# A change to a kernel

A Trainium2 kernel in raw Bass. Each change is traced through the code before it is run; then its result is given, and at the end why.

## The inputs

From the reference program:

~~~python
D_MODEL = 1024
BATCH = 1
SEQ = 256
DEPTH = 2
MEM_LEN = 256
POOL_WIDTH = D_MODEL // 2
POOL_GROUPS = 4
POOL_WINDOWS = (2, 4, 8, 16)
POOL_GROUP_IN = POOL_WIDTH // POOL_GROUPS
POOL_GROUP_OUT = D_MODEL // POOL_GROUPS
CONV_WIDTH = D_MODEL // 2
CONV_KERNEL = 31
IN_COLS = POOL_WIDTH + 2 * CONV_WIDTH + 2 * D_MODEL
N_XHEADS = 4
XHEAD_DIM = D_MODEL // N_XHEADS
D_FF = 2816
N_EXPERTS = 8
TOP_K = 2
N_DENSE = (DEPTH + 1) // 2
N_MOE = DEPTH // 2
EPS = 1e-6
kernel_name = "hybrid_pool_conformer_xattn_moe_trunk"
_drawn_inputs = setup_inputs
def setup_inputs(seed: int = 0) -> dict:
    key = jax.random.key(seed)
    ks = iter(jax.random.split(key, 32))
    f32 = jnp.float32
    def w(shape, fan_in):
        return jax.random.normal(next(ks), shape, f32) * (fan_in ** -0.5)
    def gain(shape):
        return 1.0 + 0.01 * jax.random.normal(next(ks), shape, f32)
    def bias(shape):
        return 0.01 * jax.random.normal(next(ks), shape, f32)
    return {
        "x": jax.random.normal(next(ks), (BATCH, SEQ, D_MODEL), f32),
        "mem": jax.random.normal(next(ks), (BATCH, MEM_LEN, D_MODEL), f32),
        "g_mix": gain((DEPTH, D_MODEL)),
        "w_in": w((DEPTH, D_MODEL, IN_COLS), D_MODEL),
        "w_pool": w((DEPTH, POOL_GROUPS, POOL_GROUP_IN, POOL_GROUP_OUT), POOL_GROUP_IN),
        "pool_scale": 1.0 + 0.02 * jax.random.normal(next(ks), (DEPTH, D_MODEL), f32),
        "w_dw": w((DEPTH, CONV_KERNEL, 1, CONV_WIDTH), CONV_KERNEL),
        "b_dw": bias((DEPTH, CONV_WIDTH)),
        "conv_ln_g": gain((DEPTH, CONV_WIDTH)),
        "conv_ln_b": bias((DEPTH, CONV_WIDTH)),
        "w_conv_out": w((DEPTH, CONV_WIDTH, D_MODEL), CONV_WIDTH),
        "w_mix_out": w((DEPTH, D_MODEL, D_MODEL), D_MODEL),
        "g_xattn": gain((DEPTH, D_MODEL)),
        "g_mem": gain((DEPTH, D_MODEL)),
        "w_xq": w((DEPTH, D_MODEL, D_MODEL), D_MODEL),
        "w_xkv": w((DEPTH, D_MODEL, 2 * D_MODEL), D_MODEL),
        "w_xo": w((DEPTH, D_MODEL, D_MODEL), D_MODEL),
        "g_ffn": gain((DEPTH, D_MODEL)),
        "w_ffn_gu": w((N_DENSE, D_MODEL, 2 * D_FF), D_MODEL),
        "w_ffn_down": w((N_DENSE, D_FF, D_MODEL), D_FF),
        "w_router": w((N_MOE, D_MODEL, N_EXPERTS), D_MODEL),
        "b_router": bias((N_MOE, N_EXPERTS)),
        "w_moe_gu": w((N_MOE, N_EXPERTS, D_MODEL, 2 * D_FF), D_MODEL),
        "w_moe_down": w((N_MOE, N_EXPERTS, D_FF, D_MODEL), D_FF),
        "g_final": gain((D_MODEL,)),
    }
def setup_inputs(seed=0):
    import zlib
    import numpy as np
    out = dict(_drawn_inputs(seed))
    spreads = {}
    factors = {'g_mix': 3.067,
     'conv_ln_g': 6.317,
     'conv_ln_b': 4.026,
     'g_xattn': 8.0,
     'g_mem': 8.0,
     'g_final': 185.002,
     'g_ffn': 8.0,
     'b_router': 64.0}
    for name, (base, spread) in spreads.items():
        noise = np.random.default_rng([zlib.crc32(name.encode()), seed]).standard_normal(out[name].shape)
        drawn = base * np.exp(spread * noise) if base else spread * noise
        out[name] = jnp.asarray(drawn.astype(out[name].dtype))
    for name, factor in factors.items():
        out[name] = (out[name] * factor).astype(out[name].dtype)
    return out
~~~

## The kernel

This version passes the check below. Parts that the changes do not touch are left out, as marked.

~~~python
import math
from contextlib import ExitStack
import concourse.bass as bass
from concourse import mybir
F32 = mybir.dt.float32
F32R = mybir.dt.float32r
I32 = mybir.dt.int32
ALU = mybir.AluOpType
ACT = mybir.ActivationFunctionType
X_AXIS = mybir.AxisListType.X
P = 128
EPS = 1e-6
UNIT = 2048
# ... lines 14 to 19 stand in the diff
        self.of = {}
        self.before = {}
        self.last = [None] * 8
    def add(self, label, bank):
        self.used[bank] += 1
        assert label not in self.of, label
        self.of[label] = (bank, self.used[bank])
        self.before[label], self.last[bank] = self.last[bank], label
def stream_plan(depth, n_blocks):
    units = []
    for L in range(depth):
# ... lines 31 to 63 left out
def trunk(nc, x, mem, g_mix, w_in, w_pool, pool_scale, w_dw, b_dw, conv_ln_g, conv_ln_b, w_conv_out,
          w_mix_out, g_xattn, g_mem, w_xq, w_xkv, w_xo, g_ffn, w_ffn_gu, w_ffn_down, w_router,
          b_router, w_moe_gu, w_moe_down, g_final, out):
    DEPTH, D = g_mix.shape
    S = x.shape[1]
    KC = D // P
    NT = S // P
    CW = w_dw.shape[3]
    CC = CW // P
    TAPS = w_dw.shape[1]
# ... lines 74 to 81 left out
    NE = w_moe_gu.shape[1]
    VROWS = 4 * DEPTH * KC + DEPTH * KC + 3 * DEPTH * CC
    assert (D, S, CW, DEPTH, NE) == (1024, 256, 512, 2, 8) and NB * FB == FF and VROWS <= P
    units = stream_plan(DEPTH, NB)
    NA = len(units)
    index = {u: n for n, u in enumerate(units)}
    MW = [1024, 1024, 512, 256]
    MB = len(MW)
# ... lines 90 to 98 left out
    plan = BankPlan()
    plan.add(("vec",), 0)
    def norm_id(kind, L):
        return {"mix": (0, 4), "mem": (1, 1), "xattn": (2, 5), "ffn": (3, 6), "final": (7, 7)}[kind][L]
    def plan_norm(kind, L, at=(4, 5, 6, 7), pieces=range(4)):
# ... lines 104 to 109 stand in the diff
            plan.add((kind, L, j), 2 * j + (kind == "b"))
# ... lines 111 to 122 left out
        elif kind in ("mix", "xo") and j % 2 == 0:
# ... lines 124 to 137 left out
        if (kind, j) == ("v", 1):
# ... lines 139 to 148 stand in the diff
        if (kind, j) == ("v", 3):
# ... lines 150 to 153 left out
        if kind == "gu" and j % 2 == 1:
            plan.add(("hT", L, j // 2), 2)
            if j == 1:
                for t in range(NT):
                    for n in range(2):
# ... lines 159 to 169 stand in the diff
    per = BankPlan()
# ... lines 171 to 192 left out
    with ExitStack() as ctx:
        def sb(name, shape, dt=F32):
            return ctx.enter_context(nc.sbuf_tensor(name, shape, dt))
        def sem(name):
            return ctx.enter_context(nc.semaphore(name))
        bank = [ctx.enter_context(nc.psum_tensor(f"bank{b}", [P, 512], F32)) for b in range(8)]
        bank_full = [sem(f"bank_full{b}") for b in range(8)]
# ... lines 200 to 229 left out
        WH = sb("WH", [P, HL, UNIT], F32R)
        WL = sb("WL", [P, HL, UNIT], F32R)
        xs = sb("xs", [P, NT, D])
        xn = sb("xn", [P, NT, D])
        def share(*users):
            made = []
            for tensors in users:
                with ExitStack() as scope:
                    made += [scope.enter_context(nc.sbuf_tensor(n, s, d)) for n, s, d in tensors]
            names, size = "_".join(t[0] for t in users[0]), max(
# ... lines 240 to 248 stand in the diff
            [("yh", [P, 2, D // 2], F32R), ("yl", [P, 2, D // 2], F32R)])
        hTh, hTl, fin_gain = share([("hTh", [P, 2, S], F32R), ("hTl", [P, 2, S], F32R)],
                                   [("fin_gain", [P, KC, P], F32)])
        XH = sb("XH", [P, KC, S], F32R)
# ... lines 253 to 266 stand in the diff
        PT = XH[:, 0:NT, P:2 * P]
        ident = sb("ident", [P, P])
        upper = sb("upper", [P, P])
        ones = sb("ones", [P, P])
        iota = sb("iota", [P, P])
        vec = sb("vec", [P, VROWS + DEPTH * TAPS * CC])
# ... lines 273 to 275 left out
        mhalf = sb("mhalf", [P, NT])
# ... lines 277 to 291 stand in the diff
        ebase = sb("ebase", [P, NE])
# ... lines 293 to 300 left out
        cnts = sb("cnts", [P, 4])
        n_it = sb("n_it", [1, 1], I32)
        smx = sb("smx", [P, 3, 8])
        GC = {"mix": 0, "xattn": DEPTH * KC, "mem": 2 * DEPTH * KC, "ffn": 3 * DEPTH * KC}
# ... lines 305 to 308 left out
        def gcol(kind, L, c):
            return vec[:, GC[kind] + L * KC + c:GC[kind] + L * KC + c + 1]
# ... lines 311 to 318 left out
        mem_in_s, rows_in, router_in, grow_in, gfin_in = (sem(n) for n in (
            "mem_landed", "rows_in", "router_in", "grow_in", "gfin_in"))
        c_id0, c_id, c_one, c_iota, c_cnt0, c_cnt, c_pad, vec_ready = (sem(n) for n in (
            "const_zeroed", "const_ident", "const_ones", "const_iota", "count_iota", "count_ready",
            "pads_zero", "vec_ready"))
        c_half = sem("const_minus_half")
        sq_done, var_ready, rstd_ready, xn_ready, ht_hi, ht_lo = (sem(n) for n in (
            "sq_done", "var_ready", "rstd_ready", "xn_ready", "ht_hi", "ht_lo"))
# ... lines 327 to 333 left out
        zc_ready, z_ready, z_hi, z_lo, x_add, kT_ready, v_ready, qT_ready = (sem(n) for n in (
            "zc_ready", "z_ready", "z_hi", "z_lo", "x_add", "kT_ready", "v_ready", "qT_ready"))
# ... lines 336 to 354 stand in the diff
            b, k = plan.of[label]
            return bank_full[b], k
# ... lines 357 to 364 left out
        def bk(label):
            return bank[plan.of[label][0]]
        def mbk(label):
            return bank[per.of[label][0]]
# ... lines 369 to 410 left out
        XN = {("mix", 0): 0, ("mem", 0): 1, ("mix", 1): 2, ("ffn", 1): 3}
        def xadd(L, stage, i):
            return 12 * L + {"mix": 0, "xo": 4, "ffn": 8}[stage] + i + 1
        def read(label):
            kind, *r = label
            if kind == "vec":
                return vec_ready, 1
# ... lines 418 to 427 stand in the diff
            if kind in ("mix", "xo", "ffn"):
                return x_add, xadd(L, kind, 2 * r[1] + r[2] if kind != "ffn" else 2 * r[2] + r[1])
            return {
                "a": lambda j: (cu_ready, 2 * L + j + 1),
                "b": lambda j: (sig_b, 2 * L + j + 1),
                "pin": lambda j: (pu_ready, 2 * L + j + 1),
                "gate": lambda j: (gate_ready, 8 * L + j + 1),
                "wpool": lambda b: (zp_ready, 8 * L + 2 * b + 2),
                "k": lambda j: (kT_ready, 4 * L + j + 1),
                "mean": lambda: (cen_ready, L + 1),
                "var": lambda: (cvar, L + 1),
                "cout": lambda b: (zc_ready, 4 * L + b + 1),
                "v": lambda m, t: (v_ready, 4 * L + 2 * m + t + 1),
                "q": lambda j: (qT_ready, 4 * L + j + 1),
                "score": lambda b: (p_exp, 8 * L + 2 * b + 2),
                "pT": lambda h: (pT_ready, 4 * L + h + 1),
                "pv": lambda h: (o_lo, 4 * L + h + 1),
                "gu": lambda b, t: (h_ready, 2 * b + t + 1),
                "hT": lambda b: (hT_lo, b + 1),
            }[kind](*r[1:])
# ... lines 448 to 489 left out
        def gathered(b):
            return bank[GATHER_BANK[b]][:, :].rearrange("p (c s) -> p c s", c=2)[:, :, 0:P]
# ... lines 492 to 584 left out
        for n, (kind, L, j) in enumerate(units):
# ... lines 586 to 589 left out
        for i, (kind, b, q) in enumerate(moe):
# ... lines 591 to 593 left out
        def _(pool):
# ... lines 595 to 610 left out
            for c, w in enumerate(WINDOWS):
                g.tensor_scalar(m16[:, c, :], m16[:, c, :], float(w), None, ALU.min).then_inc(c_cnt0, 1)
            g.iota(ebase[:, :], pattern=[[P, NE]], base=-1, channel_multiplier=0,
# ... lines 614 to 619 stand in the diff
                g.tensor_tensor(rs[:, N, :], vv[:, N, :], mhalf[:, :], ALU.pow).then_inc(rstd_ready, 1)
# ... lines 621 to 672 left out
            def link(ins):
# ... lines 674 to 680 stand in the diff
            link(g.tensor_tensor(COM, COM, slot1, ALU.add))
# ... lines 682 to 721 left out
        def _(act):
# ... lines 723 to 750 left out
            def x_squares(kind, L, stage, m):
                squares(norm_id(kind, L), xs, BY_HALF[2 * m:2 * m + 2],
                        lambda i, t: (x_add, xadd(L, stage, 2 * m + i)))
# ... lines 754 to 769 left out
            for n, (kind, L, j) in enumerate(units):
# ... lines 771 to 831 left out
                if kind == "cout":
                    for b in (2 * j, 2 * j + 1):
# ... lines 834 to 836 left out
                        a.activation(XH[:, 2 * b:2 * b + 2, :], gates[:, 8 + 2 * b:10 + 2 * b, :],
                                     ACT.Copy).then_inc(z_hi, 1)
# ... lines 839 to 849 stand in the diff
                    a.activation(qT[:, 2 * j:2 * j + 2, :],
                                 bk(("q", L, j))[:, :].rearrange("p (c s) -> p c s", c=2),
                                 ACT.Copy).then_inc(qT_ready, 1)
                if (kind, j) == ("q", 3):
                    act.wait_ge(rq_ready, L + 1)
                    for b in range(4):
                        act.wait_ge(nmx_ready, 4 * L + b + 1)
                        for h in range(2):
                            i = 2 * b + h
                            a.activation(prob[:, i, :], bk(("score", L, b))[:, h * S:h * S + S], ACT.Exp,
                                         bias=smx[:, 1, i:i + 1], scale=rq[:, b // 2:b // 2 + 1],
# ... lines 861 to 868 stand in the diff
                        act.wait_ge(*full(("pT", L, h)))
                        a.activation(pT[:, 2 * h:2 * h + 2, :],
                                     bk(("pT", L, h))[:, :].rearrange("p (c s) -> p c s", c=2),
                                     ACT.Copy).then_inc(pT_ready, 1)
                    for h in range(NH):
                        act.wait_ge(*full(("pv", L, h)))
                        a.activation(XH[:, 2 * h:2 * h + 2, :],
# ... lines 876 to 893 stand in the diff
                        act.wait_ge(*full(("gu", L, j // 2, t)))
# ... lines 895 to 902 left out
                if kind == "down" and j < NB - 1:
                    act.wait_ge(*full(("hT", L, j + 1)))
                    a.activation(hTh[:, :, :], bk(("hT", L, j + 1))[:, :].rearrange("p (c s) -> p c s", c=2),
                                 ACT.Copy).then_inc(hT_hi, 1)
                if kind == "down" and j == NB - 1:
                    squares(norm_id("mix", 1), xs, BY_TILE,
                            lambda i, t: (x_add, xadd(0, "ffn", 2 * t + i % 2)))
# ... lines 910 to 916 stand in the diff
            act.wait_ge(nit_ready, 1)
# ... lines 918 to 984 left out
        def _(dve):
# ... lines 986 to 988 left out
            def lo(n):
                dve.wait_ge(hi_ready, n + 1)
                s = raw[n % RING_A] if n < NA else raw[(n - NA) % RING_M]
                w = width(n)
                v.tensor_tensor(WL[:, n % HL, 0:w], s[:, 0:w], WH[:, n % HL, 0:w].bitcast(F32),
                                ALU.subtract).then_inc(lo_ready, 1)
            def norm_var(N):
                dve.wait_ge(sq_done, 4 * N + 4)
                v.scalar_tensor_tensor(vv[:, N, :], ss[:, N, :, 0], EPS, ss[:, N, :, 1], ALU.add,
                                       ALU.add).then_inc(var_ready, 1)
# ... lines 999 to 1049 left out
            for n, (kind, L, j) in enumerate(units):
# ... lines 1051 to 1157 left out
                if (kind, j) == ("v", 3):
                    for h in range(NH):
                        dve.wait_ge(o_hi, 4 * L + h + 1)
                        v.tensor_tensor(XL[:, 2 * h:2 * h + 2, :],
                                        bk(("pv", L, h))[:, :].rearrange("p (c s) -> p c s", c=2),
# ... lines 1163 to 1190 stand in the diff
                        dve.wait_ge(silu_done, 2 * b + t + 1)
# ... lines 1192 to 1214 left out
            def link(ins):
# ... lines 1216 to 1262 stand in the diff
            link(v.tensor_reduce(cnts[:, 0:1], bk(("count",))[:, 0:NE], X_AXIS, ALU.max))
# ... lines 1264 to 1281 stand in the diff
                def lo_m(i):
# ... lines 1283 to 1371 left out
        def _(pe):
            te = nc.tensor
            def claim(label):
                if plan.before[label]:
                    pe.wait_ge(*read(plan.before[label]))
                return bank[plan.of[label][0]]
            def done(ins, label):
                ins.then_inc(bank_full[plan.of[label][0]], 1)
            def mm3(out, ah, al, bh, bl, start, stop, shared=False):
                te.matmul(out, ah, bh, start=start, stop=False, skip_group_check=shared)
                te.matmul(out, ah, bl, start=False, stop=False, skip_group_check=shared)
                return te.matmul(out, al, bh, start=False, stop=stop, skip_group_check=shared)
# ... lines 1384 to 1399 left out
            def x_T(kind, L, stage, m):
                N, pieces = norm_id(kind, L), (2 * m, 2 * m + 1)
                ps = {b: claim(("norm", N, b)) for b in pieces}
                for t in range(NT):
                    pe.wait_ge(x_add, xadd(L, stage, 2 * m + t))
                    for b in pieces:
                        for c in range(2):
                            k = 2 * b + c
                            ins = te.transpose(ps[b][:, c * S + t * P:c * S + t * P + P],
                                               xs[:, t, k * P:k * P + P], ident[:, :])
                        if t == NT - 1:
                            done(ins, ("norm", N, b))
# ... lines 1412 to 1470 left out
            for n, (kind, L, j) in enumerate(units):
# ... lines 1472 to 1515 left out
                elif kind == "q":
# ... lines 1517 to 1525 left out
                    elif j > 1:
                        for c in range(2):
# ... lines 1528 to 1534 stand in the diff
                    wh, wl = split(n)
# ... lines 1536 to 1593 left out
                if (kind, j) == ("v", 3):
# ... lines 1595 to 1604 left out
                    for h in range(NH):
                        pe.wait_ge(pT_ready, 4 * L + h + 1)
                        ps = claim(("pv", L, h))
                        for dd in range(2):
                            for mc in range(2):
                                ins = te.matmul(ps[:, dd * S:dd * S + S],
# ... lines 1611 to 1634 stand in the diff
            done(te.matmul(ps[:, NE:2 * NE], upper[:, :], SEL[:, 1, :], start=False, stop=True), ("rank",))
# ... lines 1636 to 1660 stand in the diff
                back = prev is None
                prev = prev or per.last[per.of[label][0]]
                if not (back and prev[0] == "rowsT"):
                    pe.wait_ge(*mread(prev, back, turn))
# ... lines 1665 to 1671 stand in the diff
                        ps = claim_m(("hT", b, h), turn)
# ... lines 1673 to 1676 left out
                def rows_m(b):
                    pe.wait_ge(xg_in, upto(turn, 16, 16))
                    ps = claim_m(("rowsT", b), turn)
                    for c in range(4):
                        ins = te.transpose(ps[:, c * P:c * P + P], xg[:, (4 * b + c) * P:(4 * b + c) * P + P],
# ... lines 1682 to 1690 stand in the diff
                    pe.wait_ge(lo_ready, upto(turn, NM, NA + i + 1))
# ... lines 1692 to 1707 left out
                    elif kind == "gu":
                        fw, ks = MW[b], KC * 128 // MW[b]
                        if q == 0:
                            claim_m(("g", b, 0), turn)
                            if fw == 512:
# ... lines 1713 to 1726 stand in the diff
                            ins.then_inc(unit_used, 1)
# ... lines 1728 to 1741 stand in the diff
                            ins.then_inc(unit_used, 1)
                    if kind in ("g", "gu") and q == 0 and b:
                        hT_m(b - 1)
                    if (kind, b, q) == ("down", MB - 2, 0):
# ... lines 1746 to 1752 left out
                        else:
# ... lines 1754 to 1760 stand in the diff
            pe.wait_ge(PT_ready, 1)
# ... lines 1762 to 1787 left out
~~~

## The check

Each version is built for the chip and then run in the instruction-level simulator with its race detector on. The run must end, and the outputs must be finite and agree with the reference within bounds. A version can fail by a data race, a semaphore race, a deadlock, NaN or inf, wrong values, a read of memory that it has not written, or a refusal by the build. The simulator fills memory that was never written with NaN and refuses most reads of bytes that still belong to an earlier tile.

## Change 1, to the kernel above

~~~diff
--- before.py
+++ after.py
@@ -14,6 +14,7 @@
 RING_A = 4
 RING_M = 11
 HL = 3
+WARM = 6
 class BankPlan:
     def __init__(self):
         self.used = [0] * 8
@@ -104,6 +105,7 @@
         for b in pieces:
             plan.add(("norm", norm_id(kind, L), b), at[b])
     V_BANK, COUT_BANK, MIX_BANK = (6, 0), 2, (6, 4)
+    XT_BANK = (4, 5, 6, 7, 0)
     plan_norm("mix", 0)
     for (kind, L, j) in units:
         if kind in ("a", "b"):
@@ -139,10 +141,16 @@
             plan.add(("var", L), 5)
         if (kind, j) in (("mix", 2), ("q", 0)):
             plan_norm("xattn", L, (6, 7, 4, 5), (0, 1) if kind == "mix" else (2, 3))
-        if (kind, j) == ("xo", 2):
+        if (kind, L, j) == ("xo", 0, 2):
             plan_norm("ffn", L, pieces=(0, 1))
-        if (kind, L, j) in (("xo", 1, 3), ("gu", 0, 0)):
+        if (kind, L, j) == ("gu", 0, 0):
             plan_norm("ffn", L, pieces=(2, 3))
+        if (kind, L, j) == ("xo", 1, 2):
+            for i in range(2):
+                plan.add(("xT", i), XT_BANK[i])
+        if (kind, L, j) == ("xo", 1, 3):
+            for i in range(2, 5):
+                plan.add(("xT", i), XT_BANK[i])
         if (kind, j) == ("q", 3):
             for b in range(4):
                 plan.add(("score", L, b), 4 + b)
@@ -159,11 +167,10 @@
                         plan.add(("ffn", L, n, t), 4 + 2 * n + t)
         if kind == "down" and j == NB - 1:
             plan_norm("mix", 1)
-    plan.add(("logitsT",), 0)
-    plan.add(("logits",), 5)
+    plan.add(("logits",), 1)
     plan.add(("rank",), 2)
     plan.add(("count",), 3)
-    GATHER_BANK = (0, 1, 5, 6)
+    GATHER_BANK = (1, 6, 7, 4)
     for b in range(4):
         plan.add(("gather", b), GATHER_BANK[b])
     base = list(plan.used)
@@ -240,9 +247,10 @@
                 sum(math.prod(s[1:]) for n, s, d in tensors) for tensors in users)
             sb("home_" + names, [P, size])
             return made
-        MH, ML, hThm, hTlm, early0, early1 = share(
+        MH, ML, hThm, hTlm, early0, early1, xT = share(
             [("MH", [P, KC * S], F32R), ("ML", [P, KC * S], F32R)],
-            [("hThm", [P, D], F32R), ("hTlm", [P, D], F32R), ("early0", [P, D], F32), ("early1", [P, D], F32)])
+            [("hThm", [P, D], F32R), ("hTlm", [P, D], F32R), ("early0", [P, D], F32), ("early1", [P, D], F32)],
+            [("xT", [P, KC, S], F32)])
         SH, SL, ysb, sgm, yh, yl = share(
             [("SH", [P, CC, S], F32R), ("SL", [P, CC, S], F32R)],
             [("ysb", [P, D], F32), ("sgm", [P, D], F32)],
@@ -253,14 +261,11 @@
         XL = sb("XL", [P, KC, S], F32R)
         mTh = MH[:, :].rearrange("p (c s) -> p c s", s=S)
         mTl = ML[:, :].rearrange("p (c s) -> p c s", s=S)
-        xnh = MH[:, :].rearrange("p (t d) -> p t d", t=NT)
-        xnl = ML[:, :].rearrange("p (t d) -> p t d", t=NT)
         sh = sb("sh", [P, 4, FB])
         sg = sh[:, 0:2, :]
         hh = sh[:, 2:4, :]
         gain_rows = sh[:, :, :].rearrange("p a b -> p (a b)")
         PM = sb("PM", [P, NT, P])
-        PMr = hTh[:, 1, :].rearrange("p (t s) -> p t s", t=NT)
         hhm = sh[:, :, :].rearrange("p a b -> p (a b)")
         zeros = hTl[:, :, :].rearrange("p a b -> p (a b)").bitcast(F32)
         early = [early0[:, :], early1[:, :], xn[:, 0, :], xn[:, 1, :]]
@@ -277,15 +282,16 @@
         vv = sb("vv", [P, 8, NT])
         rs = sb("rs", [P, 8, NT])
         wr = sb("wr", [P, KC, NE])
-        wrh = sb("wrh", [P, KC, NE], F32R)
-        wrl = sb("wrl", [P, KC, NE], F32R)
+        wrg = sb("wrg", [P, KC, NE])
         brow = sb("brow", [1, NE])
         bias = sb("bias", [P, NE])
-        lgT = PM[0:NE, :, :].rearrange("p a b -> p (a b)")
         rq = sb("rq", [P, NT])
         unused = sb("unused", [P, 4])
-        lg = sb("lg", [P, 9, NT, NE])
-        LOG, F1, L2, F2, SEL, COM, TMP, PRI, SC = (lg[:, i] for i in range(9))
+        lg = sb("lg", [P, 10, NT, NE])
+        LOG, F1, L2, F2, SEL, COM, TMP, BEATEN, BEATS, RANK = (lg[:, i] for i in range(10))
+        beats = sb("beats", [P, NT, NE, NE])
+        tri = sb("tri", [P, NE, NE])
+        top = sb("top", [P, NE])
         m12 = sb("m12", [P, 8, NT])
         slotT = sb("slotT", [P, NT, 2 * NE + 1])
         cur = sb("cur", [P, 2, NT])
@@ -336,19 +342,20 @@
         mx_ready, nmx_ready, p_exp, rden, p_norm, pT_ready, o_hi, o_lo = (sem(n) for n in (
             "mx_ready", "nmx_ready", "p_exp", "rden", "p_norm", "pT_ready", "o_hi", "o_lo"))
         silu_done, h_ready, hT_hi, hT_lo = (sem(n) for n in ("silu_done", "h_ready", "hT_hi", "hT_lo"))
-        tab_ready, xnh_ready, xnl_ready, wr_hi, wr_lo, route, ex_ready, sel_ready = (sem(n) for n in (
-            "table_ready", "xnh_ready", "xnl_ready", "wr_hi", "wr_lo", "route", "ex_ready", "sel_ready"))
-        zero_ready, rq_ready, lgT_ready = sem("zero_ready"), sem("rq_ready"), sem("lgT_ready")
+        tab_ready, wrg_ready, xT_early, xT_late, route, ex_ready, sel_ready = (sem(n) for n in (
+            "table_ready", "wrg_ready", "xT_early", "xT_late", "route", "ex_ready", "sel_ready"))
+        zero_ready, rq_ready, tri_ready, top_ready, x_gained = (sem(n) for n in (
+            "zero_ready", "rq_ready", "tri_ready", "top_ready", "x_gained"))
         zeros_set, xrows_zero, ebase_set, dispatch, xrows_out, xg_in, gate_pair = (sem(n) for n in (
             "zeros_set", "xrows_zeroed", "expert_bases", "dispatch", "rows_dispatched", "rows_loaded",
             "gate_pair"))
         y_out, y_stored, early_go, early_in, early_add = (sem(n) for n in (
             "y_evicted", "y_stored", "early_go", "early_in", "early_added"))
-        nit_ready, cur_ready, PM_ready, PMr_ready, PT_ready, g_hi, g_lo, y_hi, y_lo, out_ready, stored = (
-            sem(n) for n in ("nit_ready", "cur_ready", "PM_ready", "PMr_ready", "PT_ready", "gather_hi",
+        nit_ready, cur_ready, PM_ready, PM0_ready, PT_ready, g_hi, g_lo, y_hi, y_lo, out_ready, stored = (
+            sem(n) for n in ("nit_ready", "cur_ready", "PM_ready", "PM0_ready", "PT_ready", "gather_hi",
                              "gather_lo", "y_hi", "y_lo", "out_ready", "stored"))
         gained, out_scaled = sem("gained"), sem("out_scaled")
-        ROUTE_DIFF, ROUTE_RANK, ROUTE_COUNT = 10, 13, 16
+        ROUTE_DIFF, ROUTE_RANK, ROUTE_PICK, ROUTE_COUNT = 10, 11, 12, 15
         DISPATCH_STEPS = 20
         POOL_STEPS = 2 + 5 * CC
         def full(label):
@@ -418,10 +425,10 @@
             if kind == "norm":
                 N, b = r
                 return (ht_hi if N == norm_id("mem", 0) else ht_lo), 4 * N + b + 1
-            if kind == "logitsT":
-                return lgT_ready, 1
+            if kind == "xT":
+                return (xT_early, r[0] + 1) if r[0] < 2 else (xT_late, r[0] - 1)
             if kind in ("logits", "rank", "count", "gather"):
-                return {"logits": (sel_ready, 4),
+                return {"logits": (sel_ready, 2),
                         "rank": (route, ROUTE_RANK), "count": (route, ROUTE_COUNT),
                         "gather": (g_lo, r[0] + 1 if r else 0)}[kind]
             L = r[0]
@@ -614,6 +621,10 @@
                    allow_small_or_imprecise_dtypes=True).then_inc(ebase_set, 1)
             g.memset(zeros, 0.0).then_inc(zeros_set, 1)
             g.memset(mhalf[:, :], -0.5).then_inc(c_half, 1)
+            g.memset(tri[:, :, :], 1.0).then_inc(tri_ready, 1)
+            pool.wait_ge(tri_ready, 1)
+            g.affine_select(out=tri[:, :, :], in_=tri[:, :, :], compare_op=ALU.is_gt, fill=0.0, base=0,
+                            pattern=[[-1, NE], [1, NE]], channel_multiplier=0).then_inc(tri_ready, 1)
             pool.wait_ge(c_half, 1)
             def rstd(N):
                 pool.wait_ge(var_ready, N + 1)
@@ -674,7 +685,7 @@
                 dp[0] += 1
                 ins.then_inc(dispatch, 1)
                 pool.wait_ge(dispatch, dp[0])
-            pool.wait_ge(route, ROUTE_RANK)
+            pool.wait_ge(route, ROUTE_PICK)
             pool.wait_ge(ebase_set, 1)
             slot1 = slotT[:, :, 0:NE]
             link(g.tensor_scalar(COM, slot1, float(P) + 0.5, float(NE * P - P), ALU.is_gt, ALU.mult))
@@ -839,11 +850,19 @@
                 if (kind, j) in (("mix", 2), ("q", 0)):
                     norm_hi("xattn", L, (0, 1) if kind == "mix" else (2, 3))
                     x_squares("xattn", L, "mix", kind == "q")
-                if (kind, j) == ("xo", 2):
+                if (kind, L, j) == ("xo", 0, 2):
                     norm_hi("ffn", L, (0, 1))
                     x_squares("ffn", L, "xo", 0)
-                if (kind, L, j) in (("xo", 1, 3), ("gu", 0, 0)):
+                if (kind, L, j) == ("gu", 0, 0):
                     norm_hi("ffn", L, (2, 3))
+                    x_squares("ffn", L, "xo", 1)
+                if (kind, L, j) == ("xo", 1, 2):
+                    x_squares("ffn", L, "xo", 0)
+                    for i in range(2):
+                        act.wait_ge(*full(("xT", i)))
+                        a.activation(xT[:, 2 * i:2 * i + 2, :], bk(("xT", i))[:, :].rearrange("p (c s) -> p c s", c=2),
+                                     ACT.Copy).then_inc(xT_early, 1)
+                if (kind, L, j) == ("xo", 1, 3):
                     x_squares("ffn", L, "xo", 1)
                 if kind == "q":
                     act.wait_ge(*full(("q", L, j)))
@@ -861,8 +880,6 @@
                                          accum_out=smx[:, 2, i:i + 1]).then_inc(p_exp, 1)
                 if (kind, L, j) == ("xo", 1, 0):
                     act.dma_start(gain_rows, g_ffn[1:2, :].to_broadcast([P, D])).then_inc(grow_in, 16)
-                    act.wait_ge(router_in, 16)
-                    a.activation(wrh[:, :, :], wr[:, :, :], ACT.Copy).then_inc(wr_hi, 1)
                 if (kind, j) == ("v", 3):
                     v_copies(L, 1)
                     for h in range(NH):
@@ -876,18 +893,16 @@
                                      bk(("pv", L, h))[:, :].rearrange("p (c s) -> p c s", c=2),
                                      ACT.Copy).then_inc(o_hi, 1)
                 if (kind, L, j) == ("xo", 1, 3):
-                    act.wait_ge(*full(("logitsT",)))
-                    a.activation(lgT[:, :], bk(("logitsT",))[0:NE, 0:S], ACT.Copy).then_inc(lgT_ready, 1)
-                    def xn_hi(t):
-                        act.wait_ge(xn_ready, 2 * XN["ffn", 1] + t + 1)
-                        a.activation(xnh[:, t], xn[:, t], ACT.Copy).then_inc(xnh_ready, 1)
-                    xn_hi(0)
                     hi(NA + 1)
+                    N = norm_id("ffn", 1)
+                    act.wait_ge(rstd_ready, N + 1)
+                    act.wait_ge(x_gained, 4)
+                    for t in range(NT):
+                        a.activation(xn[:, t, :], xn[:, t, :], ACT.Copy, scale=rs[:, N, t:t + 1]).then_inc(xn_ready, 1)
                     act.wait_ge(route, ROUTE_DIFF)
                     a.activation(m12[:, 3, :], m12[:, 2, :], ACT.Exp).then_inc(ex_ready, 1)
                     act.wait_ge(zero_ready, 1)
                     a.activation(cnts[:, 3:4], cnts[:, 2:3], ACT.Silu).then_inc(tab_ready, 1)
-                    xn_hi(1)
                 if kind == "gu" and j % 2 == 1:
                     act.wait_ge(rstd_ready, norm_id("ffn", 0) + 1)
                     for t in range(NT):
@@ -910,7 +925,10 @@
             def gather_hi(banks, at_full):
                 for b in banks:
                     act.wait_ge(*at_full(b))
-                    a.activation(XH[:, 2 * b:2 * b + 2, 0:P], gathered(b), ACT.Copy).then_inc(g_hi, 1)
+                    for c in range(2):
+                        ins = a.activation(XH[:, 2 * b + c, 0:P], gathered(b)[:, c, :], ACT.Copy,
+                                           scale=gcol("ffn", 1, 2 * b + c))
+                    ins.then_inc(g_hi, 1)
             gather_hi(range(4), lambda b: full(("gather", b)))
             act.sem_inc(y_out, 2)
             act.sem_inc(y_stored, 16)
@@ -1163,28 +1181,37 @@
                                         XH[:, 2 * h:2 * h + 2, :].bitcast(F32), ALU.subtract).then_inc(o_lo, 1)
                 if kind == "xo" and j % 2:
                     add_x(L, "xo", "xo", (j // 2,))
-                if (kind, j) == ("xo", 2):
+                if (kind, L, j) == ("xo", 0, 2):
                     norm_lo("ffn", L, (0, 1))
-                if (kind, L, j) == ("xo", 1, 2):
-                    dve.wait_ge(wr_hi, 1)
-                    dve.wait_ge(c_iota, 1)
-                    for t in range(NT):
-                        v.tensor_scalar(PRI[:, t, :], iota[:, 0:NE], -1.0, float(NE + 1), ALU.mult,
-                                        ALU.add).then_inc(sel_ready, 1)
-                    v.memset(cnts[:, 2:3], 0.0).then_inc(zero_ready, 1)
-                    v.tensor_tensor(wrl[:, :, :], wr[:, :, :], wrh[:, :, :].bitcast(F32),
-                                    ALU.subtract).then_inc(wr_lo, 1)
-                if (kind, L, j) in (("xo", 1, 3), ("gu", 0, 0)):
+                if (kind, L, j) == ("gu", 0, 0):
                     norm_lo("ffn", L, (2, 3))
                     norm_var(norm_id("ffn", L))
+                def x_with_gain(m):
+                    for t in range(NT):
+                        dve.wait_ge(sq_done, 4 * norm_id("ffn", 1) + 2 * m + t + 1)
+                        ms = slice(m * 512, m * 512 + 512)
+                        v.tensor_tensor(xn[:, t, ms], xs[:, t, ms], gain_rows[:, ms], ALU.mult).then_inc(x_gained, 1)
+                if (kind, L, j) == ("xo", 1, 2):
+                    dve.wait_ge(c_iota, 1)
+                    v.tensor_scalar(top[:, :], iota[:, 0:NE], -6.0, None, ALU.add).then_inc(top_ready, 1)
+                    v.memset(cnts[:, 2:3], 0.0).then_inc(zero_ready, 1)
+                    dve.wait_ge(router_in, 16)
+                    v.tensor_tensor(wrg[:, :, :], wr[:, :, :],
+                                    vec[:, GC["ffn"] + KC:GC["ffn"] + 2 * KC].unsqueeze(2).to_broadcast([P, KC, NE]),
+                                    ALU.mult).then_inc(wrg_ready, 1)
+                    dve.wait_ge(grow_in, 16)
+                    x_with_gain(0)
                 if (kind, L, j) == ("xo", 1, 3):
-                    N = norm_id("ffn", 1)
-                    dve.wait_ge(rstd_ready, N + 1)
-                    dve.wait_ge(grow_in, 16)
-                    def xn_with_gain(t):
-                        v.scalar_tensor_tensor(xn[:, t, :], xs[:, t, :], rs[:, N, t:t + 1], gain_rows, ALU.mult,
-                                               ALU.mult).then_inc(xn_ready, 1)
-                    xn_with_gain(0)
+                    def xT_copy(i, t, c0, nc_):
+                        dve.wait_ge(*full(("xT", i)))
+                        v.tensor_copy(xT[:, c0:c0 + nc_, t * P:t * P + P],
+                                      bk(("xT", i))[:, 0:nc_ * P].rearrange("p (c s) -> p c s", c=nc_)
+                                      ).then_inc(xT_late, 1)
+                    xT_copy(2, 0, 4, 4)
+                    xT_copy(3, 1, 4, 2)
+                    norm_var(norm_id("ffn", L))
+                    xT_copy(4, 1, 6, 2)
+                    x_with_gain(1)
                 if kind == "gu" and j % 2 == 1:
                     b = j // 2
                     for t in range(NT):
@@ -1216,47 +1243,41 @@
                 rt[0] += 1
                 ins.then_inc(route, 1)
                 dve.wait_ge(route, rt[0])
-            def wide(c):
-                return m12[:, c, :].unsqueeze(2).to_broadcast([P, NT, NE])
             dve.wait_ge(*full(("logits",)))
             for t in range(NT):
                 v.scalar_tensor_tensor(LOG[:, t, :], bk(("logits",))[:, t * NE:t * NE + NE],
                                        rs[:, norm_id("ffn", 1), t:t + 1], bias[:, :], ALU.mult,
                                        ALU.add).then_inc(sel_ready, 1)
-            dve.wait_ge(sel_ready, 4)
-            def priorities(src, m):
-                for t in range(NT):
-                    v.scalar_tensor_tensor(SC[:, t, :], src[:, t, :], m12[:, m, t:t + 1], PRI[:, t, :],
-                                           ALU.is_equal, ALU.mult).then_inc(route, 1)
-                rt[0] += NT
+            dve.wait_ge(sel_ready, 2)
+            dve.wait_ge(tri_ready, 2)
+            dve.wait_ge(top_ready, 1)
+            link(v.tensor_tensor(beats[:, :, :, :], LOG.unsqueeze(3).to_broadcast([P, NT, NE, NE]),
+                                 LOG.unsqueeze(2).to_broadcast([P, NT, NE, NE]), ALU.is_ge))
+            link(v.tensor_tensor(beats[:, :, :, :], beats[:, :, :, :],
+                                 tri[:, :, :].unsqueeze(1).to_broadcast([P, NT, NE, NE]), ALU.mult))
+            v.tensor_reduce(BEATEN, beats[:, :, :, :].rearrange("p t a b -> p t b a"), X_AXIS, ALU.add
+                            ).then_inc(route, 1)
+            rt[0] += 1
+            link(v.tensor_reduce(BEATS, beats[:, :, :, :], X_AXIS, ALU.add))
+            link(v.tensor_tensor(RANK, BEATEN, BEATS, ALU.subtract))
+            ranks = top[:, :].unsqueeze(1).to_broadcast([P, NT, NE])
+            v.tensor_tensor(SEL, RANK, ranks, ALU.is_lt).then_inc(sel_ready, 1)
+            link(v.scalar_tensor_tensor(F1, RANK, 2.0, ranks, ALU.add, ALU.is_equal))
             link(v.tensor_reduce(m12[:, 0, :], LOG, X_AXIS, ALU.max))
-            priorities(LOG, 0)
-            dve.wait_ge(route, rt[0])
-            link(v.tensor_reduce(m12[:, 4, :], SC, X_AXIS, ALU.max))
-            link(v.tensor_tensor(F1, SC, wide(4), ALU.is_equal))
             link(v.scalar_tensor_tensor(L2, F1, -3.0e38, LOG, ALU.mult, ALU.add))
             link(v.tensor_reduce(m12[:, 1, :], L2, X_AXIS, ALU.max))
-            priorities(L2, 1)
-            v.tensor_tensor(m12[:, 2, :], m12[:, 1, :], m12[:, 0, :], ALU.subtract).then_inc(route, 1)
-            dve.wait_ge(route, rt[0])
-            rt[0] += 1
+            link(v.tensor_tensor(m12[:, 2, :], m12[:, 1, :], m12[:, 0, :], ALU.subtract))
             assert rt[0] == ROUTE_DIFF
-            link(v.tensor_reduce(m12[:, 5, :], SC, X_AXIS, ALU.max))
-            link(v.tensor_tensor(F2, SC, wide(5), ALU.is_equal))
-            v.tensor_tensor(SEL, F1, F2, ALU.add).then_inc(sel_ready, 1)
-            xn_with_gain(1)
             dve.wait_ge(*full(("rank",)))
             link(v.scalar_tensor_tensor(slotT[:, :, 0:NE],
                                         bk(("rank",))[:, 0:NT * NE].rearrange("p (t e) -> p t e", t=NT), 1.0,
                                         SEL, ALU.add, ALU.mult))
             assert rt[0] == ROUTE_RANK
             for t in range(NT):
-                ins = v.tensor_scalar(PMr[:, t, :], iota[:, :], slotT[:, t, 0:1], None, ALU.is_equal)
-            ins.then_inc(PMr_ready, 1)
-            for t in range(NT):
-                dve.wait_ge(xnh_ready, t + 1)
-                v.tensor_tensor(xnl[:, t], xn[:, t], xnh[:, t].bitcast(F32),
-                                ALU.subtract).then_inc(xnl_ready, 1)
+                v.tensor_scalar(PM[:, t, :], iota[:, :], slotT[:, t, 0:1], rs[:, norm_id("ffn", 1), t:t + 1],
+                                ALU.is_equal, ALU.mult).then_inc(PM0_ready, 1)
+            link(v.scalar_tensor_tensor(F2, RANK, 1.0, ranks, ALU.add, ALU.is_equal))
+            assert rt[0] == ROUTE_PICK
             link(v.tensor_scalar(slotT[:, :, NE:2 * NE], slotT[:, :, 0:NE], -float(P), None, ALU.add))
             link(v.memset(slotT[:, :, 2 * NE:2 * NE + 1], 0.0))
             dve.wait_ge(*full(("count",)))
@@ -1264,18 +1285,22 @@
             assert rt[0] == ROUTE_COUNT
             link(v.tensor_scalar(cnts[:, 1:2], cnts[:, 0:1], float(P), float(NE), ALU.is_gt, ALU.mult))
             v.tensor_scalar(n_it[:, 0:1], cnts[0:1, 1:2], float(NE - 1), None, ALU.add).then_inc(nit_ready, 1)
-            lo(NA + 1)
             def gather_lo(banks, want):
                 for b in banks:
                     dve.wait_ge(g_hi, want(b))
-                    v.tensor_tensor(XL[:, 2 * b:2 * b + 2, 0:P], gathered(b),
-                                    XH[:, 2 * b:2 * b + 2, 0:P].bitcast(F32), ALU.subtract).then_inc(g_lo, 1)
-            gather_lo(range(4), lambda b: b + 1)
+                    for c in range(2):
+                        kk = 2 * b + c
+                        ins = v.scalar_tensor_tensor(XL[:, kk, 0:P], gathered(b)[:, c, :], gcol("ffn", 1, kk),
+                                                     XH[:, kk, 0:P].bitcast(F32), ALU.mult, ALU.subtract)
+                    ins.then_inc(g_lo, 1)
             dve.wait_ge(ex_ready, 1)
             link(v.tensor_scalar(m12[:, 6, :], m12[:, 3, :], 1.0, None, ALU.add))
             v.reciprocal(m12[:, 6, :], m12[:, 6, :]).then_inc(gate_pair, 1)
             dve.wait_ge(gate_pair, 1)
             v.tensor_tensor(m12[:, 7, :], m12[:, 3, :], m12[:, 6, :], ALU.mult).then_inc(gate_pair, 1)
+            gather_lo((0, 1), lambda b: b + 1)
+            lo(NA + 1)
+            gather_lo((2, 3), lambda b: b + 1)
             dve.wait_ge(nit_ready, 1)
             n = dve.value_load(n_it[0:1, 0:1], min_val=NE - 1, max_val=2 * NE - 1)
             def turn_vector(turn, last):
@@ -1528,7 +1553,17 @@
                             q_part(L, j, c, range(KC))
                 elif kind == "xo":
                     token_major(n, kind, L, j, XH, XL, j < 2 and (lambda k: (o_lo, 4 * L + k // 2 + 1)))
-                    if j == 2:
+                    if (L, j) == (1, 2):
+                        for i in range(2):
+                            ps = claim(("xT", i))
+                            for t in range(NT):
+                                pe.wait_ge(x_add, xadd(1, "xo", t))
+                                for c in range(2):
+                                    kk = 2 * i + c
+                                    ins = te.transpose(ps[:, c * S + t * P:c * S + t * P + P],
+                                                       xs[:, t, kk * P:kk * P + P], ident[:, :])
+                            done(ins, ("xT", i))
+                    if (L, j) == (0, 2):
                         x_T("ffn", L, "xo", 0)
                 elif kind == "gu":
                     b = j // 2
@@ -1611,24 +1646,37 @@
                                                 v_sb[:, mc, h * HD + dd * P:h * HD + dd * P + P],
                                                 pT[:, 2 * h + mc, :], start=(mc == 0), stop=(mc == 1))
                         done(ins, ("pv", L, h))
-            N = norm_id("ffn", 1)
-            ps = claim(("logitsT",))
-            def logits_T(chunks):
-                for k in chunks:
-                    pe.wait_ge(ht_lo, 4 * N + k // 2 + 1)
-                    ins = mm3(ps[0:NE, 0:S], wrh[:, k, :], wrl[:, k, :], XH[:, k, :], XL[:, k, :], k == 0,
-                              k == KC - 1)
+            def late_xT(i, t, chunks):
+                ps = claim(("xT", i))
+                for c, kk in enumerate(chunks):
+                    ins = te.transpose(ps[:, c * P:c * P + P], xs[:, t, kk * P:kk * P + P], ident[:, :])
+                done(ins, ("xT", i))
+            def logits(t, chunks):
+                for kk in chunks:
+                    ins = te.matmul(bk(("logits",))[:, t * NE:t * NE + NE], xT[:, kk, t * P:t * P + P], wrg[:, kk, :],
+                                    start=(t, kk) == (0, 0), stop=(t, kk) == (1, KC - 1), skip_group_check=True)
                 return ins
-            pe.wait_ge(wr_lo, 1)
-            logits_T(range(4))
-            x_T("ffn", 1, "xo", 1)
-            done(logits_T(range(4, KC)), ("logitsT",))
-            ps = claim(("logits",))
-            pe.wait_ge(lgT_ready, 1)
-            for t in range(NT):
-                ins = te.transpose(ps[:, t * NE:t * NE + NE], lgT[:, t * P:t * P + P], ident[0:NE, 0:NE])
-            done(ins, ("logits",))
-            pe.wait_ge(sel_ready, 5)
+            pe.wait_ge(x_add, xadd(1, "xo", 2))
+            late_xT(2, 0, range(4, KC))
+            pe.wait_ge(wrg_ready, 1)
+            pe.wait_ge(xT_early, 2)
+            claim(("logits",))
+            logits(0, (0, 1))
+            pe.wait_ge(x_add, xadd(1, "xo", 3))
+            late_xT(3, 1, (4, 5))
+            late_xT(4, 1, (6, 7))
+            logits(0, (2, 3))
+            logits(1, range(4))
+            pe.wait_ge(xT_late, 1)
+            logits(0, range(4, KC))
+            pe.wait_ge(xT_late, 2)
+            logits(1, (4, 5))
+            pe.wait_ge(xT_late, 3)
+            done(logits(1, (6, 7)), ("logits",))
+            for i in range(WARM):
+                te.matmul(bank[4][:, :], XH[:, 0, 0:P], XH[:, 0:2, :].rearrange("p c s -> p (c s)"), start=True,
+                          stop=True)
+            pe.wait_ge(sel_ready, 3)
             ps = claim(("rank",))
             te.matmul(ps[:, 0:NE], upper[:, :], SEL[:, 0, :], start=True, stop=True)
             te.matmul(ps[:, NE:2 * NE], ones[:, :], SEL[:, 0, :], start=True, stop=False)
@@ -1636,25 +1684,18 @@
             ps = claim(("count",))
             te.matmul(ps[:, 0:NE], ones[:, :], SEL[:, 0, :], start=True, stop=False)
             done(te.matmul(ps[:, 0:NE], ones[:, :], SEL[:, 1, :], start=False, stop=True), ("count",))
-            def gather(b, first=False):
-                for c in range(2):
-                    k = 2 * b + c
-                    o = bank[GATHER_BANK[b]][:, c * 2 * P:c * 2 * P + 2 * P].rearrange("p (a s) -> p a s", a=2)
-                    for i, (src, t) in enumerate(((xnh, 0), (xnh, 1), (xnl, 0), (xnl, 1))):
-                        if first and b == 0 and c == 0 and i >= 2:
-                            pe.wait_ge(xnl_ready, t + 1)
-                        ins = te.matmul(o, src[:, t, k * P:k * P + P],
-                                        PMr[:, t, :].unsqueeze(1).to_broadcast([P, 2, P]), start=(i == 0),
-                                        stop=(i == 3))
-                ins.then_inc(bank_full[GATHER_BANK[b]], 1)
-            pe.wait_ge(xnh_ready, NT)
-            pe.wait_ge(PMr_ready, 1)
-            for b in range(4):
-                claim(("gather", b))
-                gather(b, True)
+            def gather(b):
+                ps = claim(("gather", b))
+                for t in range(NT):
+                    pe.wait_ge(PM0_ready, t + 1)
+                    for c in range(2):
+                        kk = 2 * b + c
+                        ins = te.matmul(ps[:, c * 2 * P:c * 2 * P + P], xs[:, t, kk * P:kk * P + P], PM[:, t, :],
+                                        start=(t, c) == (0, 0), stop=(t, c) == (NT - 1, 1), skip_group_check=True)
+                done(ins, ("gather", b))
+            for b in range(3):
+                gather(b)
             pe.wait_ge(nit_ready, 1)
-            for b in (2, 3, 4, 7):
-                pe.wait_ge(*read(plan.last[b]))
             n = pe.value_load(n_it[0:1, 0:1], min_val=NE - 1, max_val=2 * NE - 1)
             def claim_m(label, turn):
                 prev = per.before[label]
@@ -1665,7 +1706,7 @@
                 return mbk(label)
             def done_m(ins, label):
                 ins.then_inc(bank_full[per.of[label][0]], 1)
-            def turn_tensor(turn, last):
+            def turn_tensor(turn, last, first=False):
                 def hT_m(b):
                     for h in range(max(1, MW[b] // 512)):
                         pe.wait_ge(h_ready, upto(turn, MP, 2 * NB + piece[b, h] + 1))
@@ -1682,9 +1723,16 @@
                                            ident[:, :])
                     done_m(ins, ("rowsT", b))
                 for i, (kind, b, q) in enumerate(moe):
-                    if i == 0:
+                    if first and i == 1:
+                        gather(3)
+                    if first and i < 4:
+                        pe.wait_ge(g_lo, i + 1)
+                    if first and i == 4:
+                        for bb in (0, 5, 2, 3):
+                            pe.wait_ge(*read(plan.last[bb]))
+                    if not first and i == 0:
                         pe.wait_ge(g_lo, upto(turn, 2, 3))
-                    if i == 2:
+                    if not first and i == 2:
                         pe.wait_ge(g_lo, upto(turn, 2, 4))
                     if kind == "down" and q % 2 == 0:
                         pe.wait_ge(hT_lo, upto(turn, MP, NB + piece[b, q // 2] + 1))
@@ -1713,14 +1761,14 @@
                                 claim_m(("u", b, 0), turn)
                         for k in range(ks):
                             kk = ks * q + k
-                            xh, xl, first, final = XH[:, kk, 0:P], XL[:, kk, 0:P], kk == 0, kk == KC - 1
+                            xh, xl, opens, final = XH[:, kk, 0:P], XL[:, kk, 0:P], kk == 0, kk == KC - 1
                             o = k * 2 * fw
-                            ins = mm3(mbk(("g", b, 0))[:, :], xh, xl, wh[:, o:o + 512], wl[:, o:o + 512], first, final)
+                            ins = mm3(mbk(("g", b, 0))[:, :], xh, xl, wh[:, o:o + 512], wl[:, o:o + 512], opens, final)
                             if final:
                                 done_m(ins, ("g", b, 0))
                             if fw == 512:
                                 ins = mm3(mbk(("u", b, 0))[:, :], xh, xl, wh[:, o + 512:o + 1024],
-                                          wl[:, o + 512:o + 1024], first, final)
+                                          wl[:, o + 512:o + 1024], opens, final)
                                 if final:
                                     done_m(ins, ("u", b, 0))
                         if q < fw // 128 - 1:
@@ -1728,14 +1776,14 @@
                     else:
                         wh = wh.rearrange("p (k n) -> p k n", k=2)
                         wl = wl.rearrange("p (k n) -> p k n", k=2)
-                        first, final = (b, q) == (0, 0), b == MB - 1
+                        opens, final = (b, q) == (0, 0), b == MB - 1
                         for m in range(2):
-                            ps = claim_m(("y", m), turn) if first else bank[3 + m]
+                            ps = claim_m(("y", m), turn) if opens else bank[3 + m]
                             ms = slice(m * 512, m * 512 + 512)
                             for k in range(2):
                                 ks = slice((2 * q + k) * P, (2 * q + k) * P + P)
                                 ins = mm3(ps[:, :], hThm[:, ks], hTlm[:, ks], wh[:, k, ms], wl[:, k, ms],
-                                          first and k == 0, final and k == 1)
+                                          opens and k == 0, final and k == 1)
                             if final:
                                 done_m(ins, ("y", m))
                         if not final:
@@ -1754,7 +1802,8 @@
                             rows_m(0)
                     if (kind, b, q) == ("down", MB - 2, 1) and not last:
                         rows_m(1)
-            with pe.Fori(0, n) as it:
+            turn_tensor(0, False, True)
+            with pe.Fori(1, n) as it:
                 turn_tensor(it, False)
             turn_tensor(n, True)
             turn = n
~~~

### Trace

1. Hunks in order.
 - `WARM = 6`. `XT_BANK = (4,5,6,7,0)`. The plan swaps norm ffn/1 for `("xT", i)`, moves logits to bank 1, drops `logitsT`, and sets `GATHER_BANK` to (1,6,7,4).
 - `xT` shares the home of `MH`/`ML`. `xnh`, `xnl`, `PMr`, `lgT`, `wrh` and `wrl` go. `wrg`, `beats`, `tri`, `top` and a tenth `lg` plane come.
 - New semaphores: `wrg_ready`, `xT_early`, `xT_late`, `tri_ready`, `top_ready`, `x_gained`, `PM0_ready`. Route constants become 10, 11, 12, 15.
 - Pool builds `tri` and waits for `ROUTE_PICK`. ACT copies `xT`, scales `xn`, and applies the gain in `gather_hi`.
 - DVE makes `wrg`, `top`, the gained `xn`, a new ranking and `PM`. PE does transposes, fp32 logits, warm matmuls, a new gather and a peeled turn 0.

2. Space. `xT` takes 8·256 = 2048 words of a 4096-word home, ending where `early0` starts. `beats` adds 512 B, `tri` 256 B and the tenth `lg` plane 64 B, while `wrh` and `wrl` (512 B) leave and `wrg` adds 256 B. Growth is small.

3. Is `xT` written over live memory? `ACT.Copy` into `xT[:, 2*i:2*i+2, :]` follows `full(("xT", i))`. PE issues those transposes after the layer-1 `v` matmuls, and the Trainium skill's TensorE page says matmuls complete in program order. The last reads of `mTh`/`mTl` are therefore over.

4. Do the logits see complete operands? xT(0) and xT(1) hold chunks 0..3 for both t, 512 columns each. xT(2) in bank 6 holds chunks 4..7 of t=0 after `x_add` piece 2. xT(3) and xT(4) in banks 7 and 0 hold chunks 4,5 and 6,7 of t=1 after piece 3. `logits(0, 4..7)` waits for `xT_late` 1, `logits(1,(4,5))` for 2 and `logits(1,(6,7))` for 3. DVE makes these copies in that order, so the counts match.

5. Do the two logits regions survive one start? Only (t,kk)=(0,0) has `start`. It clears the written bits of all of bank 1, columns 8..15 included. `logits(1, ...)` first overwrites there, then adds. The gather works alike: (0,0) starts, (0,c=1) at column 256 overwrites, and t=1 adds to both. Correct under the Trainium skill's PSUM page.

6. Do the six warm matmuls in bank 4 disturb xT(0)? PE has passed `xT_early` >= 2, so ACT has read banks 4 and 5. They read `XH`, whose next writer is `gather_hi`, behind a later `bank_full`. `gather(3)` starts afresh in bank 4. No conflict.

7. `xn`. DVE waits for `sq_done` 24+2m+t+1 and `grow_in` 16, writes four pieces and raises `x_gained` to 4. ACT waits for `x_gained` 4 and `rstd_ready` 7 before the in-place scale by `rs`, which makes two `xn_ready` increments, as many as the removed DVE code made.

8. Ranking. The old `PRI` expression implies iota starting at 1. `tri` keeps a<b, so `RANK` = BEATEN−BEATS = rank−7+a, while `top` = a+1−6 = a−5. `SEL` (`is_lt`) gives rank<2. RANK+2==top gives rank 0 and RANK+1==top gives rank 1. Ties go to the lower index. The values are right.

9. Route counts: beats 1, masked 2, BEATEN 3, BEATS 4, RANK 5, F1 6, max 7, L2 8, second max 9, difference 10. Then rank slots 11, F2 12, two slot steps 14, count 15. All asserts hold. `SEL` raises `sel_ready` to 3, as PE expects.

10. Removed waits. The block at `(xo,1,3)` on DVE held `dve.wait_ge(rstd_ready, N + 1)` with N = 6, together with `dve.wait_ge(grow_in, 16)`. The second reappears at `(xo,1,2)`. Does the first? The new block is `xT_copy(2...)`, `xT_copy(3...)`, `norm_var(6)`, `xT_copy(4...)`, `x_with_gain(1)`. Its waits are `full(xT)`, `sq_done` 28 and `sq_done` 27/28. None names `rstd_ready`.

11. Who reads `rs[:, 6, :]` on DVE? After `dve.wait_ge(*full(("logits",)))` the `LOG` instruction takes `rs[:, norm_id("ffn", 1), t:t + 1]` as its scalar. The writer is Pool: `g.tensor_tensor(rs[:, N, :], vv[:, N, :], mhalf[:, :], ALU.pow).then_inc(rstd_ready, 1)`, started by DVE's own `var_ready` increment.

12. Is the order carried by another path? Bank 1 is filled by PE after `x_add`, `wrg_ready`, `xT_early` 2 and `xT_late` 3. ACT's early copies and DVE's late copies depend on transposes of raw `xs`, never on `rs`. The old route ran through the explicit wait and no longer exists. ACT alone waits for `rstd_ready` 7, after `hi(NA + 1)`, and signals by `xn_ready` and later `ex_ready`. DVE waits for `ex_ready` only after the route. `sq_done` precedes the write. `tri_ready` and `top_ready` come after `LOG` in program order, and `tri` is early Pool work. DVE lines 1192-1214 are left out. No printed line closes the read.

13. The `PM` write reads the same `rs` after `full(("rank",))`. That count depends on `SEL`, so on `LOG`, and adds no Pool ordering. It is the same unordered pair.

14. Remaining places. `gather_lo` for block 3 on DVE waits for `g_hi` 4, hence for `gather(3)` at PE's i=1. PE reaches i=1 after `g_lo` 1, and DVE supplies `gather_lo((0,1))` before `lo(NA+1)`. PE's unit 1 comes after `gather(3)`, so no cycle appears in the printed lines. Renaming `first` to `opens` avoids the clash with the new parameter.

15. Weighing. Bank reuse, flags, ranking and counts come out sound. The fault met first is the DVE read of `rs` for norm 6 in `LOG`: with the `rstd_ready` wait gone, the Pool write and this read have no semaphore path on any schedule. The pow probably ends earlier in time, so values may be fine, but a race detector goes by ordering. The forecast is a data race on `rs`; the one reservation is the omitted DVE stretch.

Verdict before the run: it fails with a data race (chance of passing: 15 in 100).

### Result

The version failed with a data race.

~~~text
RaceCondition: Single-core race (core 0)
READ(rs) without proper synchronization with prior op WRITE(rs) which is Pool instruction #82, but this READ is only synchronized with Pool instructions through #81.
Prior Instruction I-986 :  PL TensorTensor wait:S[var_ready]>=7 out=[dt.float32@rs_set+12:[[16, 128], [1, 2]]] in=[dt.float32@vv_set+12:[[16, 128], [1, 2]], dt.float32@mhalf_set:[[2, 128], [1, 2]]] op=AluOpType.pow  update:S[rstd_ready]++1
Current Instruction I-3677 : DVE TensorScalarPtr wait:S[bank_full1]>=26 out=[dt.float32@lg_set:[[160, 128], [1, 8]]] in=[dt.float32@bank1_set:[[512, 128], [1, 8]], dt.float32@rs_set+12:[[16, 128], [1, 1]], dt.float32@bias_set:[[8, 128], [1, 8]]] op0=AluOpType.mult reverse0=False op1=AluOpType.add reverse1=False apply_transpose=False is_tensor_scalar_addr=False is_scalar_tensor_tensor=True is_tensor_tensor_scan=False negate_second_output=False  update:S[sel_ready]++1
~~~

## Trying a fix

Steps 10 to 12 found this fault: the WRITE is the pow for norm 6, Pool instruction #82 with `rstd_ready`, and the READ is I-3677, `LOG`, behind only `bank_full1` >= 26. The repair owes DVE a wait for 7; placed before `LOG`, it also orders the later `PM` reads of step 13.

~~~diff
--- before.py
+++ after.py
@@ -1245,4 +1245,5 @@
                 dve.wait_ge(route, rt[0])
             dve.wait_ge(*full(("logits",)))
+            dve.wait_ge(rstd_ready, norm_id("ffn", 1) + 1)
             for t in range(NT):
                 v.scalar_tensor_tensor(LOG[:, t, :], bk(("logits",))[:, t * NE:t * NE + NE],
~~~

The pow raises `rstd_ready` to 7, so the new wait orders it before both `LOG` reads and, by DVE program order, before both `PM` writes. It cannot close a cycle through DVE, since `norm_var` has already raised `var_ready` to 7 earlier on that engine. No count or space changes. What remains is a second fault hidden behind this one, in the peeled turn, the reused banks or left-out lines; that is the smaller weight. Chance of passing: 82 in 100.

The patched version passed the check.

The run confirms that the wait closes the race and that no other fault stops the check; the patched version was not run on a chip. The patch cures the fault and adds no order beyond need, since `LOG` uses the result of the `pow` at once. It keeps the whole change and gives up no overlap that was correct. The `PM` reads follow the same wait, so no second place needs mending.

## Why change 1 failed

A read on one engine of what another wrote needs a semaphore path from the write. The rule is the checker's, and the Trainium skill's architecture page likewise says that engines synchronize only through semaphores and that unsynced access is a real hazard. Before the change, the wait ahead of `xn_with_gain(0)` also protected `LOG` by DVE's program order. A chip is exposed: a late `pow` would give wrong logits. How often it would lose was not run.

The trace in hindsight. The forecast of a data race was right. Steps 10 to 12 decided it: they list the waits of the removed DVE block, miss `rstd_ready` 7 among the new ones, and trace bank 1 back to work that never reads `rs`. The message settles the doubt about the left-out DVE stretch: it gives no edge to the Pool write. Steps 3 and 8 lean on left-out lines (the reads of `mTh` and `mTl`, the start of iota), and the patched version passes with both unchanged. The `PM` read of step 13 is covered by the same added wait.

To carry over. When a change moves a computation to another engine and its wait goes along, list every later read or write on the old engine that the wait also ordered, and find a remaining semaphore path to each from the work that the wait covered.
